# A change to a kernel

A Trainium2 kernel in raw Bass. Each change is traced through the code before it is run; then its result is given, and at the end why.

## The inputs

From the reference program:

~~~python
D_MODEL = 2048
BATCH = 1
SEQ = 512
DEPTH = 1
DEC_BATCH = 1
DEC_SEQ = 32
PAST_LEN = 128
CHUNK = 64
LEFT_CHUNKS = 8
WINDOW = LEFT_CHUNKS * CHUNK
BAND = (LEFT_CHUNKS + 1) * CHUNK
HEAD_DIM = 128
D_A = D_MODEL // 2
N_HEADS_A = D_A // HEAD_DIM
D_M = D_MODEL // 4
N_HEADS_M = D_M // HEAD_DIM
N_MEM = 256
D_RNN = D_MODEL // 4
N_RNN_BLOCKS = 8
RNN_BLOCK = D_RNN // N_RNN_BLOCKS
CONV_B = 4
LRU_C = 8.0
D_FF = 3 * D_MODEL
CONV_F = 3
REL_CLIP = 256
EPS = 1e-6
D_MIX = D_A + D_M + D_RNN
D_IN = 3 * D_A + D_M + 2 * D_RNN
SPLITS = (D_A, 2 * D_A, 3 * D_A, 3 * D_A + D_M, 3 * D_A + D_M + D_RNN)
NEG = -1e30
kernel_name = 'hybrid_stream_chunk_encoder'
~~~

The reference program's inputs, by name, type and shape:

~~~text
x_prompt: float32 [1, 512, 2048]
x_sample: float32 [1, 32, 2048]
cache_a_k: float32 [1, 1, 128, 8, 128]
cache_a_v: float32 [1, 1, 128, 8, 128]
cache_mem_k: float32 [1, 1, 256, 4, 128]
cache_mem_v: float32 [1, 1, 256, 4, 128]
cache_b_conv: float32 [1, 1, 3, 512]
state_b_h: float32 [1, 1, 512]
cache_f_conv: float32 [1, 1, 2, 12288]
mem_prompt: float32 [1, 256, 2048]
g_attn: float32 [1, 2048]
w_in: float32 [1, 2048, 4608]
g_q_a: float32 [1, 128]
g_k_a: float32 [1, 128]
rel_table: float32 [1, 8, 513]
g_q_m: float32 [1, 128]
g_k_m: float32 [1, 128]
g_mem: float32 [1, 2048]
w_mem_kv: float32 [1, 2048, 1024]
conv_b_w: float32 [1, 4, 512]
conv_b_b: float32 [1, 512]
w_rg_a: float32 [1, 8, 64, 64]
b_rg_a: float32 [1, 512]
w_rg_i: float32 [1, 8, 64, 64]
b_rg_i: float32 [1, 512]
lru_lambda: float32 [1, 512]
w_out: float32 [1, 2048, 2048]
g_ffn: float32 [1, 2048]
w_up: float32 [1, 2048, 12288]
conv_f_w: float32 [1, 3, 12288]
conv_f_b: float32 [1, 12288]
w_down: float32 [1, 6144, 2048]
~~~

## The kernel

This version passes the check below. Parts that the changes do not touch are left out, as marked.

~~~python
from contextlib import ExitStack
import concourse.bass as bass
from concourse import mybir
ALU = mybir.AluOpType
ACT = mybir.ActivationFunctionType
F32 = mybir.dt.float32
F32R = mybir.dt.float32r
P = 128
D = 2048
KT = D // P
SEQ, DEC = 512, 32
ROWS = SEQ + DEC
HALF = ROWS // 2
BODY = SEQ - HALF
N_MEM = 256
HA, HM = 8, 4
D_A, D_M, D_RNN = HA * P, HM * P, 512
RT = D_RNN // P
PAST = 128
# ... lines 20 to 28 left out
Q_TILES = SEQ // P
# ... lines 30 to 32 left out
U_MEM = 0
U_QX = U_MEM + 2 * HM
U_HEAD = U_QX + 2 * HM
U_GB = U_HEAD + 3 * HA
# ... lines 37 to 42 left out
FF_TILES = UP + KT
# ... lines 44 to 46 left out
for _name, _w in (("g_attn", KT), ("g_mem", KT), ("g_ffn", KT), ("g_q_a", 1), ("g_k_a", 1),
# ... lines 48 to 59 left out
N_X1ROWS = N_HEAD + 2 * HA
# ... lines 61 to 78 left out
def encoder(nc, xT, memT, cache_kT, cache_v, cache_mkT, cache_mv, params, rel_table, w_in,
            w_mem_kv, w_rg_a, w_rg_i, w_out, w_up, w_down,
            yT, kT_out, vT_out, mkT_out, mvT_out, b_conv_out, b_h_out, f_conv_out):
    with ExitStack() as ctx:
        def sb(name, shape, dt=F32):
            return ctx.enter_context(nc.sbuf_tensor(name, shape, dt))
        def sem(name):
            return ctx.enter_context(nc.semaphore(name))
# ... lines 87 to 95 left out
        rstd = sb("rstd", [P, 2, HALF])
# ... lines 97 to 114 left out
        vT = place(at, "vT", [P, ROWS])
        memk = place(at, "memk", [P, HM, N_MEM])
        memv = place(at, "memv", [P, HM, 2, P])
# ... lines 118 to 121 left out
        prob.append(place(at, "prob_s", [P, N_MEM]))
# ... lines 123 to 148 left out
        early = [t[:, c, 0:N_MEM] for t in (z, sq, sd) for c in range(2)]
        early += [vT[:, 0:N_MEM], vT[:, N_MEM:2 * N_MEM]]
# ... lines 151 to 153 left out
        spread, table = probT[0:HA, 0:EXT], probT[0:HA, EXT:EXT + 2 * REL + 1]
        slots = [ctx.enter_context(nc.psum_tensor(f"out{n}", [P, 2, 512], F32)) for n in range(4)]
        scores, flip = slots[2][:, 0, :], slots[2][:, 1, :]
        means = slots[3]
        ext_dram = nc.dram_tensor("bias_by_distance", [HA, EXT], F32, kind="Internal")
        skew_dram = nc.dram_tensor("bias_skewed", [HA, P, SEQ], F32, kind="Internal")
# ... lines 160 to 184 left out
        dve_step = sem("dve_step")
        act_step = sem("act_step")
        row_squares = sem("row_squares")
        sums_ready = sem("sums_ready")
        prepared = sem("prepared")
        lam_ready = sem("lam_ready")
        lam_exp = sem("lam_exp")
        squares = sem("squares")
        means_ready = sem("means_ready")
        roots_ready = sem("roots_ready")
        normed = sem("normed")
        scores_ready = sem("scores_ready")
        logits_ready = sem("logits_ready")
        exps_ready = sem("exps_ready")
        probs_ready = sem("probs_ready")
        flip_ready = sem("flip_ready")
        flip_read = sem("flip_read")
        k_out = sem("k_out")
        v_out = sem("v_out")
        mk_out = sem("mk_out")
        xb_ready = sem("xb_ready")
        b_tap = sem("b_tap")
        conv_ready = sem("conv_ready")
        gate_ready = sem("gate_ready")
        gate_open = sem("gate_open")
        decay_ready = sem("decay_ready")
        ratio_ready = sem("ratio_ready")
        scale_ready = sem("scale_ready")
        g_gelu = sem("g_gelu")
        mixed = sem("mixed")
        edges = sem("edges")
        up_ready = sem("up_ready")
        f_tap = sem("f_tap")
        gate_conv = sem("gate_conv")
        gate_gelu = sem("gate_gelu")
        h_ready = sem("h_ready")
        h_hi = sem("h_hi")
        h_lo = sem("h_lo")
        y_out = sem("y_out")
        small_out = sem("small_out")
        def col(name, n=0):
            if isinstance(n, int):
                return par[:, PAR[name] + n:PAR[name] + n + 1]
            return par[:, bass.ds(n + PAR[name], 1)]
        def halves(ap):
            return ap.rearrange("p (c n) -> p c n", c=2)
        def k_major(w):
            return w.rearrange("(k p) n -> p k n", p=P)
        def flips_before(a):
            return W_M + PER_M * a if a <= HM else W_A + PER_A * (a - HM)
        def keys(a, t):
            if a < HM:
                return N_MEM
            return (t + 1) * P if t < Q_TILES else PAST + DEC
        def probT_at(a, t):
            if a < HM:
                return t * N_MEM
# ... lines 242 to 247 stand in the diff
        def x_early(u):
            return {6: range(0, 6), 7: range(6, KT)}.get(u, range(0))
        def ff_order(g):
            order = []
            for j in range(GROUP):
                order += [("up", j, 0), ("up", j, 1)]
                if j == 0 and g > 0:
                    order += [("down", q, 0) for q in range(DOWN)]
            return order
        def apart(engine, more):
            if not isinstance(more, int):
                engine.sem_inc(set_apart, 1)
        class Chain:
            def __init__(self, engine, semaphore):
                self.engine, self.semaphore, self.n, self.more = engine, semaphore, 0, 0
            def link(self, instruction):
                self.n += 1
# ... lines 265 to 273 left out
        def _(sp):
            def load(u, src, more=0):
# ... lines 276 to 279 left out
                sp.dma_start(raw[:, u % 2, :].rearrange("p (k n) -> p k n", k=src.shape[1]),
                             src).then_inc(raw_loaded[u % 2], 16)
# ... lines 282 to 290 left out
            def m_past(m):
                if m == 0:
                    sp.wait_ge(sums_ready, 2)
                if m >= 2:
                    sp.wait_ge(flip_ready, flips_before(m - 1))
                load_past(m, cache_mkT[m],
                          cache_mv.rearrange("(c p) h d -> h p c d", p=P)[m])
            def head_loads(h, hr, flips=0, logits=0):
                sp.wait_ge(flip_ready, flips_before(HM + h - 1) + flips)
# ... lines 300 to 313 left out
            def store(dst, h, src, semaphore):
                out = dst[h] if isinstance(h, int) else dst[bass.ds(h, 1)].rearrange("o p n -> (o p) n")
                sp.dma_start(out, src).then_inc(semaphore, 16)
# ... lines 317 to 320 left out
            def store_v(h, hr, more=0):
                sp.wait_ge(tile_read, U_HEAD + PER_H * (h + 1) + PER_H * more)
                apart(sp, more)
                store(vT_out, hr, vT[:, :], v_out)
# ... lines 325 to 327 left out
            for n in range(4):
                sp.dma_start(rows[:, 4 * n:4 * n + 4, 0:N_MEM],
# ... lines 330 to 337 left out
            sp.wait_ge(xhi, KT)
            sp.wait_ge(xlo, KT)
            sp.wait_ge(sums_ready, 1)
            for n in range(4):
                sp.dma_start(rows[:, 4 * n:4 * n + 4, :],
                             k_major(xT)[:, 4 * n:4 * n + 4, :]).then_inc(x_in[n], 16)
                if n < 3:
                    load(5 + n, mem_w(5 + n))
            load(U_QX, in_w(3 * D_A))
            sp.wait_ge(rg_zeroed, 1)
            for g, w in enumerate((w_rg_a, w_rg_i)):
                for b in range(2):
                    half = slice(CHUNK * b, CHUNK * (b + 1))
                    sp.dma_start(rg[half, g, :, half],
                                 w.rearrange("(t b) i j -> b i t j", b=2)[b]).then_inc(gates_in, 16)
            sp.dma_start(par[:, n_early:], params[:, n_early:]).then_inc(conv_f_in, 16)
            def store_mem_k(n):
                sp.wait_ge(normed, N_MEMK + n + 1)
# ... lines 356 to 362 stand in the diff
            store_mem_k(3)
            for n in range(HM):
                store_mem_v(n)
            sp.wait_ge(ext_stored, 16)
            sp.dma_start(skew_dram.ap(), bass.AP(ext_dram, P - 1, [[EXT, HA], [-1, P], [1, SEQ]])
                         ).then_inc(skew_stored, 16)
            for m in range(1, HM):
                for n in range(2):
                    load(U_QX + 2 * m + n, in_w(3 * D_A + n * D_M + m * P))
                if m >= 1:
                    m_past(m - 1)
            sp.wait_ge(skew_stored, 16)
            def period(h, hr, i=0):
                u, more = U_HEAD + PER_H * h, 2 * PER_H * i
                load(u, in_w(hr * P), more)
                if h >= 1:
                    head_loads(h - 1, hr - 1, 2 * PER_A * i, 2 * TILES * i)
                if h >= 2:
# ... lines 381 to 393 left out
            head_loads(HA - 1, HA - 1)
            store_v(HA - 2, HA - 2)
            load(U_GB + 1, in_w(3 * D_A + D_M + D_RNN + P))
            load(U_GB + 2, in_w(3 * D_A + D_M + D_RNN + 2 * P))
            store_k(HA - 1, HA - 1)
            load(U_GB + 3, in_w(3 * D_A + D_M + D_RNN + 3 * P))
            store_v(HA - 1, HA - 1)
# ... lines 401 to 424 left out
                load(U_FF + 2 * j + 1, up_w(0, j, 1))
            with sp.Fori(0, NG - 1) as i:
                u = U_LOOP
                for j in range(GROUP):
                    for gate in range(2):
                        load(u, up_w(i + 1, j, gate), FF_PER * i)
                        u += 1
                    if j == 0:
                        for q in range(DOWN):
                            load(u, down_w(i, q), FF_PER * i)
                            u += 1
            for q in range(DOWN):
                load(U_LAST + q, down_w(NG - 1, q))
            sp.wait_ge(up_ready, 2 * FT)
            sp.dma_start(f_conv_out, f_last[:]).then_inc(small_out, 16)
            ends = [DOWN_TILES * q for q in range(DOWN)] + list(range(KT - DOWN_TILES + 2, KT + 1))
            for a, b in zip(ends, ends[1:]):
                sp.wait_ge(tile_read, tiles_through(U_LAST - 1) + b)
                sp.dma_start(k_major(yT)[:, a:b, :], rows[:, a:b, :]).then_inc(y_out, 16)
            sp.wait_ge(mk_out, 16 * HM)
            sp.wait_ge(k_out, 16 * HA)
            sp.wait_ge(v_out, 16 * (HM + HA))
            sp.wait_ge(small_out, 16 * 3)
            sp.wait_ge(y_out, 16 * (len(ends) - 1))
        @block.gpsimd
        def _(pool):
            chain = Chain(pool, pool_step)
            nc.gpsimd.memset(mean_rows[:], 1.0 / D).then_inc(consts, 1)
            nc.gpsimd.memset(mean_head[:], 1.0 / P).then_inc(consts, 1)
            nc.gpsimd.memset(eps[:], EPS).then_inc(consts, 1)
            nc.gpsimd.memset(zero[:], 0.0).then_inc(consts, 1)
            chain.link(nc.gpsimd.memset(ident[:], 0.0))
            nc.gpsimd.affine_select(out=ident[:], in_=ident[:], compare_op=ALU.not_equal, fill=1.0,
                                    base=0, pattern=[[-1, P]], channel_multiplier=1
                                    ).then_inc(consts, 1)
            nc.gpsimd.memset(rg[:], 0.0).then_inc(rg_zeroed, 1)
            nc.gpsimd.memset(xb[:, 0:CB - 1], 0.0).then_inc(consts, 1)
            def sum_squares(total, square, width, ready, squared=[]):
                for k in range(KT):
                    ready(k)
                    tile = rows[:, k, 0:width]
                    if k == 0:
                        chain.link(nc.gpsimd.tensor_tensor(total[:, 0:width], tile, tile, ALU.mult))
                        continue
                    if k < KT - len(squared):
                        term = square[:, 0:width]
# ... lines 471 to 473 left out
                    add = nc.gpsimd.tensor_tensor(total[:, 0:width], total[:, 0:width], term, ALU.add)
# ... lines 475 to 482 left out
            sum_squares(sum0, sq0, N_MEM, mem_ready, early)
            pool.wait_ge(sums_ready, 1)
            pool.wait_ge(means_ready, N_MEMROWS + 1)
            def x_ready(k):
                if k < KT - len(early_x):
                    pool.wait_ge(x_in[k // 4], 16)
                else:
                    pool.wait_ge(row_squares, len(early) + k - (KT - len(early_x)) + 1)
            sum_squares(sum0, sq0, ROWS, x_ready, early_x)
            def mask(h, i=0):
                pool.wait_ge(bias_in[h % 2], 16 * (h // 2 + 1) + 16 * i)
                apart(pool, i)
                nc.gpsimd.memset(bias[0:CHUNK, h % 2, SEQ - CHUNK:SEQ], MASKED).then_inc(bias_masked, 1)
            mask(0)
            with pool.Fori(0, 3) as i:
                mask(1, i)
                mask(2, i)
            mask(HA - 1)
            pool.wait_ge(flip_read, flips_before(HM + HA))
            pool.wait_ge(mixed, RT)
            pool.wait_ge(k_out, 16 * HA)
            pool.wait_ge(v_out, 16 * (HM + HA))
            pool.wait_ge(xlo, 4 * KT)
            sum_squares(sum1, sq1, ROWS, lambda k: pool.wait_ge(tile_read, U_OUT + k + 1))
            for n in range(2):
                nc.gpsimd.memset(upb[n][:, 0:CF - 1], 0.0).then_inc(edges, 1)
        @block.scalar
        def _(act):
            def hi(u, more=0, tiles=0):
                if u:
                    act.wait_ge(hi_split, u + more)
                act.wait_ge(raw_loaded[u % 2], 16 * (u // 2 + 1) + 8 * more)
                if u >= 2:
                    act.wait_ge(tile_ready, tiles_through(u - 2) + tiles)
                nc.scalar.copy(wh[:, u % 2, :], raw[:, u % 2, :]).then_inc(hi_split, 1)
            def split_rows(gain, first, end, ready, at=11, between=None, tiles=range(KT)):
                for k in tiles:
                    ready(k)
                    src, dst = rows[:, k, first:end], xh[:, k, first:end]
                    if gain is None:
                        nc.scalar.copy(dst, src).then_inc(xhi, 1)
                    else:
                        nc.scalar.mul(dst, src, col(gain, k)).then_inc(xhi, 1)
                    if between and k == at:
                        between()
            def square(n, u, more=0, tiles=0, width=ROWS):
                act.wait_ge(tile_read, u + 1 + tiles)
                act.wait_ge(means_ready, n + more)
                src, dst = (z[:], sq[:]) if width == ROWS else (z[:, 0, 0:width], sq[:, 0, 0:width])
                nc.scalar.activation(dst, src, ACT.Square).then_inc(squares, 1)
            def root(n, more=0, width=ROWS, out=sd):
# ... lines 534 to 536 left out
                if width == ROWS:
                    dst, src = out[:], means[:, :, 0:HALF]
                else:
                    dst, src = out[:, 0, 0:width], means[:, 0, 0:width]
                nc.scalar.activation(dst, src, ACT.Sqrt, bias=eps[:]).then_inc(roots_ready, 1)
# ... lines 542 to 547 left out
            def read_prob(a, t, more=0):
                w = flips_before(a) + (2 if a >= HM else 0) + t
                act.wait_ge(flip_ready, w + 1 + PER_A * more)
                at = probT_at(a, t)
                if t < Q_TILES:
                    n = keys(a, t)
                    nc.scalar.copy(probT[:, at:at + n], flip[:, 0:n]).then_inc(flip_read, 1)
                elif a < HM:
                    nc.scalar.copy(probT[:, at:at + 2 * DEC], flip[:, 0:2 * DEC]).then_inc(flip_read, 1)
                else:
                    chain.link(nc.scalar.copy(probT[:, at:at + DEC], flip[:, 0:DEC]))
                    nc.scalar.copy(probT[0:DEC, at + DEC:at + 2 * DEC],
                                   flip[0:DEC, DEC:2 * DEC]).then_inc(flip_read, 1)
            def read_v(h, s, more=0):
                act.wait_ge(flip_ready, flips_before(HM + h) + s + 1 + PER_A * more)
                if s == 0:
                    nc.scalar.copy(v_rows[:, 0:Q_TILES, :],
                                   flip.rearrange("p (t n) -> p t n", n=P)).then_inc(flip_read, 1)
                else:
                    nc.scalar.copy(v_rows[0:DEC, Q_TILES, :], flip[0:DEC, 0:P]).then_inc(flip_read, 1)
            def read_output(a, s, slot, more=0):
                w = flips_before(a + 1) - 2 + s
                act.wait_ge(flip_ready, w + 1 + PER_A * more)
                n, at = (SEQ, 0) if s == 0 else (DEC, SEQ)
                dst = rows[:, slot, at:at + n] if isinstance(slot, int) else \
                    rows[:, bass.ds(slot, 1), at:at + n].rearrange("p o n -> p (o n)")
                nc.scalar.copy(dst, flip[:, 0:n]).then_inc(flip_read, 1)
            def memory_head(m, beat):
                if beat == 8:
                    read_output(m, 1, HA + m)
                if beat == 7:
                    read_output(m, 0, HA + m)
# ... lines 580 to 614 left out
                                         ).then_inc(decay_ready, 1)
                if beat == 5:
                    act.wait_ge(ratio_ready, j + 1)
                    nc.scalar.activation(tan, tan, ACT.Sqrt, bias=zero[:]).then_inc(scale_ready, 1)
            def head_norm(beat, h, q_or_k, i=0):
                n = N_HEAD + 2 * h + q_or_k
                if beat == 0:
                    square(n, U_HEAD + PER_H * h + q_or_k, 4 * i, 2 * PER_H * i)
                else:
                    root(n, 4 * i)
            chain = Chain(act, act_step)
            act.wait_ge(consts, 6)
            act.wait_ge(params_in, 16)
            act.wait_ge(prepared, 1)
            nc.scalar.activation(lam[:, 1, :], lam[:, 0, :], ACT.Exp, scale=-1.0).then_inc(lam_exp, 1)
            hi(0)
            split_rows("g_mem", 0, N_MEM, lambda k: act.wait_ge(mem_in[k // 4], 16))
            hi(1)
# ... lines 633 to 638 stand in the diff
            hi(3)
            root(N_MEMROWS, width=N_MEM)
            for u in range(3, U_QX):
                hi(u + 1)
                for what, n in mem_steps(u):
# ... lines 644 to 666 stand in the diff
                    hi(u + 1)
                    for beat in range(4):
                        if beat == 0 and m >= 2:
                            memory_head(m - 2, 8)
                        recurrence(m - 1, beat)
                        memory_head(m - 1, beat)
                        recurrence(m - 1, beat, True)
                if m == 0:
                    hi(u + 2)
                    root(N_XROWS)
                square(N_QM + m, u)
                for beat in range(4, 8):
                    if beat == 5:
                        if m >= 1:
                            hi(u + 2)
                        root(N_QM + m)
                    if m >= 1:
                        recurrence(m - 1, beat)
                        memory_head(m - 1, beat)
            for beat in range(12):
                if beat in (4, 8):
                    head_norm(0, 0, beat // 4 - 1)
                if beat in (0, 5, 8):
                    hi(U_HEAD + 1 + beat // 4)
# ... lines 691 to 698 left out
            def period(h, hr, i=0):
                u, more = U_HEAD + PER_H * h, 2 * PER_H * i
                for beat in range(12):
                    if beat in (4, 8):
                        head_norm(0, h, beat // 4 - 1, i)
                    if beat % 4 == 0:
                        hi(u + 1 + beat // 4, more, more)
# ... lines 706 to 717 left out
            for beat in range(12):
                if beat % 4 == 0:
                    hi(U_GB + 1 + beat // 4)
                band_head(HA - 1, HA - 1, beat)
                if beat in (7, 11):
                    gelu_gate(beat // 4 - 1)
            hi(U_OUT)
            gelu_gate(2)
            def o_ready(k):
                if k == 0:
                    act.wait_ge(rows_used, 2)
                    act.wait_ge(flip_read, flips_before(HM + HA))
# ... lines 730 to 732 left out
                if k >= HA + HM:
                    act.wait_ge(mixed, k - HA - HM + 1)
            split_rows(None, 0, ROWS, o_ready, 11, lambda: hi(U_OUT + 1))
            for n in range(1, 4):
                hi(U_OUT + n + 1)
            with act.Fori(0, 2) as i:
                for n in range(4):
                    hi(U_OUT + 5 + n, 4 * i, 4 * i)
            for u in range(U_OUT + 13, U_FF + 1):
                hi(u)
# ... lines 743 to 748 left out
            split_rows("g_ffn", 0, ROWS, x1_ready, 11, lambda: hi(U_FF + 1))
            act.wait_ge(conv_f_in, 16)
            root(N_X1ROWS, out=sd1)
            def feed(g0, i=0, gr=0):
                order = ff_order(g0)
                u = U_FF if g0 == 0 else U_LOOP
                for pos, (kind, j, gate) in enumerate(order):
                    if g0 or pos:
                        hi(u + pos + 1, FF_PER * i, FF_TILES * i)
# ... lines 758 to 782 left out
            def write_h(g, i, j):
# ... lines 784 to 787 left out
                chain.link(nc.scalar.copy(hh[:, j, 0:SEQ], cv[0][:, 0:SEQ]))
                nc.scalar.copy(hh[:, j, SEQ:ROWS], cv[0][:, SEQ + CF - 1:]).then_inc(h_hi, 1)
# ... lines 790 to 795 left out
            hi(U_LAST + 1)
            for q in range(1, DOWN - 1):
                hi(U_LAST + q + 1)
        @block.vector
        def _(dve):
            chain = Chain(dve, dve_step)
            link = chain.link
            def lo(u, more=0):
                if u:
                    dve.wait_ge(lo_split, u + more)
                dve.wait_ge(hi_split, u + 1 + more)
                nc.vector.tensor_tensor(wl[:, u % 2, :], raw[:, u % 2, :],
                                        wh[:, u % 2, :].bitcast(F32), ALU.subtract).then_inc(lo_split, 1)
            def split_rows(count, gain, first, end, at=11, between=None, tiles=range(KT)):
                for k in tiles:
                    dve.wait_ge(xhi, count + k + 1)
                    src, high, dst = (t[:, k, first:end] for t in (rows, xh, xl))
                    if gain is None:
                        ins = nc.vector.tensor_tensor(dst, src, high.bitcast(F32), ALU.subtract)
                    else:
                        ins = nc.vector.scalar_tensor_tensor(dst, src, col(gain, k), high.bitcast(F32),
                                                             ALU.mult, ALU.subtract)
                    ins.then_inc(xlo, 1)
                    if between and k == at:
                        between()
            def psum(t):
                if t < U_QX:
                    return mem_bank(t)
                return slots[t % 2][:, :, 0:HALF]
            def read_z(u, n, more=0, norms=0, width=ROWS):
                dve.wait_ge(normed, n + norms)
                dve.wait_ge(tile_ready, u + 1 + more)
                if width == ROWS:
                    dst, src, r = z[:], psum(u), rstd[:]
                else:
# ... lines 831 to 845 stand in the diff
                if width == ROWS:
                    r, src = sd[:], z[:]
                    dst = halves(dst)
                else:
                    r, src = sd[:, 0, 0:width], z[:, 0, 0:width]
                link(nc.vector.reciprocal(r, r))
                nc.vector.scalar_tensor_tensor(dst, src, gain, r, ALU.mult, ALU.mult).then_inc(normed, 1)
            def row_factor(n, src, width=ROWS):
                dve.wait_ge(roots_ready, n + 1)
                dst, src = (rstd[:], src[:]) if width == ROWS else \
                    (rstd[:, 0, 0:width], src[:, 0, 0:width])
                nc.vector.reciprocal(dst, src).then_inc(normed, 1)
                dve.wait_ge(normed, n + 1)
            def logits(a, t, more=0):
                n, w = (P if t < Q_TILES else DEC), keys(a, t)
                dve.wait_ge(scores_ready, TILES * a + t + 1 + TILES * more)
                if a >= 1:
                    before = flips_before(a - 1) + (2 if a > HM else 0) + t + 1
                    dve.wait_ge(flip_ready, before + PER_A * more)
# ... lines 865 to 889 left out
            def recurrence(j, beat):
                def tap(k):
                    return col("conv_b_w", k * RT + j)
                if beat == 0:
                    u = U_QX + 2 * j + 1
                    dve.wait_ge(tile_ready, u + 1)
                    src = psum(u)
                    nc.vector.tensor_tensor(
                        xb[:, CB - 1:CB - 1 + HALF], src[:, 0, :], rstd[:, 0, :], ALU.mult)
                    nc.vector.tensor_tensor(
                        xb[:, CB - 1 + HALF:CB - 1 + SEQ], src[:, 1, 0:BODY], rstd[:, 1, 0:BODY], ALU.mult)
                    at = SEQ + 2 * (CB - 1)
                    nc.vector.tensor_tensor(xb[:, at:at + DEC], src[:, 1, BODY:HALF],
                                            rstd[:, 1, BODY:HALF], ALU.mult).then_inc(tile_read, 1)
# ... lines 904 to 909 left out
                if beat == 1:
                    dve.wait_ge(b_tap, j + 1)
                    dve.wait_ge(xb_ready, j + 1)
                    for k in range(CB - 2, -1, -1):
# ... lines 914 to 916 left out
                        ins = nc.vector.scalar_tensor_tensor(xc[:, SEQ:ROWS], xb[:, at:at + DEC],
                                                             tap(k), xc[:, SEQ:ROWS], ALU.mult, ALU.add)
                        if k:
                            link(ins)
                    ins.then_inc(conv_ready, 1)
# ... lines 922 to 929 left out
                if beat == 6:
                    dve.wait_ge(scale_ready, j + 1)
                    link(nc.vector.tensor_tensor(gi, gi, tan, ALU.mult))
                    out = rows[:, HA + HM + j, :]
# ... lines 934 to 949 left out
            lo(0)
            split_rows(0, "g_mem", 0, N_MEM)
            lo(1)
# ... lines 953 to 967 left out
            v.tensor_copy(spread[:, 0:flat], table[:, 2 * REL:2 * REL + 1].to_broadcast([HA, flat]))
            v.tensor_copy(spread[:, flat:EXT], table[:, 2 * REL:2 * REL - (EXT - flat):-1]
                          ).then_inc(spread_ready, 1)
            lo(2)
            lo(3)
            row_factor(N_MEMROWS, sd, N_MEM)
            for u in range(3, U_QX):
                for step, (what, n) in enumerate(mem_steps(u)):
                    if what == "k":
                        read_z(n, N_MEMK + n, width=N_MEM)
                    else:
                        read_v(HM + n, n, width=N_MEM)
                    if step == 0:
                        lo(u + 1)
                    if what == "k":
                        normalise(N_MEMK + n, memk[:, n, :], col("g_k_m"), width=N_MEM)
                split_rows(KT, "g_attn", N_MEM, ROWS, tiles=x_early(u))
            split_rows(2 * KT, "g_attn", 0, N_MEM, tiles=range(KT // 4))
            read_v(U_QX - 1, HM - 1, width=N_MEM)
            split_rows(2 * KT, "g_attn", 0, N_MEM, 11, lambda: lo(U_QX + 1), range(KT // 4, KT))
            for m in range(HM):
                u = U_QX + 2 * m
                if m >= 1:
                    for beat in range(4):
                        recurrence(m - 1, beat)
                        if beat == 0:
                            lo(u + 1)
                        head(m - 1, beat)
                if m == 0:
                    lo(u + 2)
# ... lines 998 to 1010 stand in the diff
                    if beat in (4, 8):
                        read_z(u + beat // 4 - 1, N_HEAD + 2 * h + beat // 4 - 1, more, 4 * i)
                    if h == 0:
                        recurrence(HM - 1, beat)
                    if beat in ((0, 4, 8) if h else (0, 5, 8)):
                        lo(u + 1 + beat // 4, more)
                    if beat == 0 and h >= 1:
                        read_v(u - 1, HM + h - 1, more, 2 * i)
                    if beat == 6:
                        dve.wait_ge(scores_ready, TILES * (a + 1) + 2 * TILES * i)
                        normalise(N_HEAD + 2 * h, qT[:, :], scale_q[:, 0:1], 4 * i)
                    if beat == 10:
                        if h >= 1:
                            dve.wait_ge(k_out, 16 * h + 32 * i)
                        normalise(N_HEAD + 2 * h + 1, kT[:, :], col("g_k_a"), 4 * i)
                    head(a, beat, 2 * i)
            period(0)
# ... lines 1028 to 1033 left out
            def read_g(j):
# ... lines 1035 to 1037 left out
                v.tensor_tensor(z[:], psum(U_GB + j), rstd[:], ALU.mult
                                ).then_inc(tile_read, 1)
            def mix_g(j):
                dve.wait_ge(g_gelu, j + 1)
                out = halves(rows[:, HA + HM + j, :])
                v.tensor_tensor(out, z[:], out, ALU.mult).then_inc(mixed, 1)
                dve.wait_ge(mixed, j + 1)
            for beat in range(12):
                if beat % 4 == 0:
                    lo(U_GB + 1 + beat // 4)
                if beat == 0:
                    read_v(U_GB - 1, HM + HA - 1)
                head(HM + HA - 1, beat)
# ... lines 1051 to 1054 left out
            lo(U_OUT)
# ... lines 1056 to 1060 left out
            split_rows(3 * KT, None, 0, ROWS, KT // 2 - 1, last_gate, range(KT // 2))
            split_rows(3 * KT, None, 0, ROWS, 11, lambda: lo(U_OUT + 1), range(KT // 2, KT))
            def add_mix(m, mm, more=0):
# ... lines 1064 to 1069 left out
                v.tensor_tensor(x, psum(t), x, ALU.add).then_inc(tile_read, 1)
            for m in range(3):
                lo(U_OUT + m + 2)
# ... lines 1073 to 1077 left out
            with dve.Fori(0, 3) as i:
                for n in range(4):
                    lo(U_OUT + 5 + n, 4 * i)
                    add_mix(3 + n, 4 * i + 3 + n, 4 * i)
            split_rows(4 * KT, "g_ffn", 0, ROWS, tiles=range(KT // 2))
            add_mix(KT - 1, KT - 1)
            dve.wait_ge(tile_read, U_FF)
            split_rows(4 * KT, "g_ffn", 0, ROWS, 11, lambda: lo(U_FF + 1), range(KT // 2, KT))
# ... lines 1086 to 1088 left out
            def up_tile(g, i, gr, t, unit, held):
# ... lines 1090 to 1094 left out
                src = slots[t % 4]
# ... lines 1096 to 1098 left out
                v.tensor_tensor(body, src[:, :, 0:BODY], rstd[:, :, 0:BODY], ALU.mult)
                v.tensor_tensor(tail, src[:, :, BODY:HALF], rstd[:, :, BODY:HALF], ALU.mult
# ... lines 1101 to 1114 left out
                last = v.scalar_tensor_tensor(out[:], buf[:, 0:up_w - 2], col("conv_f_w", tile),
# ... lines 1116 to 1135 left out
            def feed(g0, i=0, gr=0):
                order = ff_order(g0)
                u = U_FF if g0 == 0 else U_LOOP
                for pos, (kind, q, _) in enumerate(order):
                    if g0 or pos:
                        lo(u + pos + 1, FF_PER * i)
# ... lines 1142 to 1156 left out
            lo(U_LAST + 1)
            for q in range(DOWN):
                if 0 < q < DOWN - 1:
                    lo(U_LAST + q + 1)
                add_down(U_LAST + q, q)
        @block.tensor
        def _(pe):
            mm = nc.tensor.matmul
            def products(out, weights, high, low, first, last):
                w_high, w_low = weights
                for c, (dst, hs, ls) in enumerate(zip(out, high, low)):
                    mm(dst, w_high, hs, start=first, stop=False)
                    mm(dst, w_high, ls, start=False, stop=False)
                for c, (dst, hs) in enumerate(zip(out, high)):
                    ins = mm(dst, w_low, hs, start=False, stop=last)
                return ins
            def unit(u, between=lambda beat: None, more=0, first=None, width=ROWS, tiles=None, bank=None,
# ... lines 1174 to 1176 left out
                tiles = more if tiles is None else tiles
                slot = slots[t % 2] if bank is None else slots[bank]
                reuse = 4 if t < U_QX or t >= U_FF + 2 else 2
                if t >= reuse:
                    pe.wait_ge(tile_read, t - reuse + 1 + tiles)
                n = [(0, width)] if width < HALF else [(0, HALF), (HALF, ROWS)]
                out = [slot[:, c, 0:b - a] for c, (a, b) in enumerate(n)]
                if width < HALF:
                    out = [mem_bank(t)]
                w = [buf[:, u % 2, :].rearrange("p (k n) -> p k n", k=KT) for buf in (wh, wl)]
                for k in range(KT):
                    if first is not None:
                        pe.wait_ge(xlo, first + k + 1)
                    ins = products(out, [x[:, k, :] for x in w], [xh[:, k, a:b] for a, b in n],
                                   [xl[:, k, a:b] for a, b in n], k == 0, k == KT - 1)
                    if k == KT // 2 - 1 and stage_ends:
                        ins.then_inc(rows_used, 1)
                    if k == KT - 1:
                        ins.then_inc(tile_ready, 1)
                    if k % 4 == 3:
                        between(k // 4)
            def mean(n, matrix, square, more=0, width=ROWS):
                if n > 0:
                    pe.wait_ge(roots_ready, n + more)
                if width < ROWS:
                    mm(means[:, 0, 0:width], matrix[:], square[:, 0:width],
                       start=True, stop=True).then_inc(means_ready, 1)
                    return
                for c in range(2):
                    ins = mm(means[:, c, 0:HALF], matrix[:], square[:, c * HALF:(c + 1) * HALF],
                             start=True, stop=True)
                ins.then_inc(means_ready, 1)
            def flat(ap):
                return ap.rearrange("p c n -> p (c n)")
            def head_mean(n, count, more=0, width=ROWS):
                pe.wait_ge(squares, count + more)
                mean(n, mean_head, flat(sq[:]), more, width)
            def score(a, t, more=0):
# ... lines 1215 to 1224 left out
                if t < Q_TILES:
                    key = memk[:, a, :] if a < HM else kT[:, 0:keys(a, t)]
                    ins = mm(scores[:, 0:keys(a, t)], q[:, t * P:(t + 1) * P], key, start=True, stop=True)
                elif a < HM:
                    ins = mm(scores[0:DEC, 0:N_MEM], q[:, SEQ:ROWS], cached, start=True, stop=True)
                else:
                    mm(scores[0:DEC, 0:PAST], q[:, SEQ:ROWS], cached[:, 0:PAST], start=True, stop=True)
                    ins = mm(scores[0:DEC, PAST:PAST + DEC], q[:, SEQ:ROWS], kT[:, SEQ:ROWS],
                             start=True, stop=True)
                ins.then_inc(scores_ready, 1)
            def flip_free(w, more=0):
                if w:
                    pe.wait_ge(flip_read, w + more)
            def turn(dst, src):
                n = src.shape[0]
                return nc.tensor.transpose(dst, src, ident[0:n, 0:n])
            def flip_prob(a, t, more=0):
                w = flips_before(a) + (2 if a >= HM else 0) + t
                pe.wait_ge(probs_ready, TILES * a + t + 1 + TILES * more)
                flip_free(w, PER_A * more)
                if t < Q_TILES:
                    for c in range(keys(a, t) // P):
                        ins = turn(flip[:, c * P:(c + 1) * P], prob[t][:, c * P:(c + 1) * P])
                else:
                    apart(pe, more)
                    turn(flip[:, 0:DEC], prob[t][0:DEC, 0:P])
                    n = P if a < HM else DEC
                    ins = turn(flip[0:n, DEC:2 * DEC], prob[t][0:DEC, P:P + n])
                ins.then_inc(flip_ready, 1)
            def flip_memory(m):
# ... lines 1255 to 1261 stand in the diff
                flip_free(flips_before(HM + h) + s, PER_A * more)
                if s == 0:
                    for t in range(Q_TILES):
                        ins = turn(flip[:, t * P:(t + 1) * P], vT[:, t * P:(t + 1) * P])
                else:
                    ins = turn(flip[0:DEC, 0:P], vT[:, SEQ:ROWS])
                ins.then_inc(flip_ready, 1)
            def output(a, s, more=0):
                flip_free(flips_before(a + 1) - 2 + s, PER_A * more)
                if s == 0:
                    for t in range(Q_TILES):
                        n = keys(a, t) // P
                        for c in range(n):
                            value = memv[:, a, c, :] if a < HM else v_rows[:, c, :]
                            at = probT_at(a, t) + c * P
                            ins = mm(flip[:, t * P:(t + 1) * P], value, probT[:, at:at + P],
                                     start=c == 0, stop=c == n - 1)
                else:
                    at = probT_at(a, Q_TILES)
                    mm(flip[:, 0:DEC], past[:, a % 2, 2, :], probT[:, at:at + DEC], start=True, stop=False)
                    if a < HM:
                        ins = mm(flip[:, 0:DEC], past[:, a % 2, 3, :], probT[:, at + DEC:at + 2 * DEC],
                                 start=False, stop=True)
                    else:
                        ins = mm(flip[:, 0:DEC], v_rows[0:DEC, Q_TILES, :],
                                 probT[0:DEC, at + DEC:at + 2 * DEC], start=False, stop=True)
                ins.then_inc(flip_ready, 1)
# ... lines 1289 to 1305 left out
            def gate(j, n):
# ... lines 1307 to 1310 left out
                for c in range(2):
                    ins = mm(means[:, c, 0:HALF], rg[:, n, j, :], xc[:, c * HALF:(c + 1) * HALF],
                             start=True, stop=True)
                ins.then_inc(gate_ready, 1)
            pe.wait_ge(consts, 6)
            def mem_between(u):
                def between(beat):
                    if u == 2 and beat == 1:
                        pe.wait_ge(sums_ready, 1)
                        mean(N_MEMROWS, mean_rows, sum0, width=N_MEM)
                    for n, (what, m) in enumerate(mem_steps(u)):
                        if beat != (2, 3)[n]:
                            continue
                        if what == "k":
                            head_mean(N_MEMK + m, m + 1, width=N_MEM)
# ... lines 1326 to 1328 left out
            for u in range(U_QX):
                unit(u, mem_between(u), width=N_MEM, first=0 if u == 0 else None,
                     stage_ends=u == U_QX - 1)
            pe.wait_ge(gates_in, 16 * 4)
            for m in range(HM):
                u = U_QX + 2 * m
# ... lines 1335 to 1383 left out
            for j in range(RT):
                unit(U_GB + j, lambda beat, j=j: band_head(HA - 1, 4 * j + beat),
# ... lines 1386 to 1391 left out
            pe.wait_ge(flip_read, flips_before(HM + HA))
            def down(u, i=0):
# ... lines 1394 to 1396 left out
                for n in range(DOWN_TILES):
# ... lines 1398 to 1400 left out
                    for k in range(GROUP):
                        parts = [[x[:, k, c * HALF:(c + 1) * HALF] for c in range(2)] for x in (hh, hl)]
                        ins = products(out, [x[:, k, n * P:(n + 1) * P] for x in w], *parts,
                                       k == 0, k == GROUP - 1)
                    ins.then_inc(tile_ready, 1)
            def feed(g0, i=0):
                u = U_FF if g0 == 0 else U_LOOP
                for pos, (kind, j, _) in enumerate(ff_order(g0)):
# ... lines 1409 to 1420 left out
                    unit(u + pos, between, FF_PER * i, first=4 * KT if t == U_FF else None,
                         tiles=FF_TILES * i, bank=t % 4)
# ... lines 1423 to 1428 left out
            for k in range(GROUP):
                pe.wait_ge(h_lo, GROUP * (NG - 1) + k + 1)
                parts = [[x[:, k, c * HALF:(c + 1) * HALF] for c in range(2)] for x in (hh, hl)]
                for n in range(DOWN_TILES):
# ... lines 1433 to 1435 left out
                    ins = products(out, [x[:, k, n * P:(n + 1) * P] for x in w], *parts,
                                   k == 0, k == GROUP - 1)
                    if k == GROUP - 1:
                        ins.then_inc(tile_ready, 1)
# ... lines 1440 to 1443 left out
_OUTS = [("yT", (D, ROWS)), ("kT", (HA, P, ROWS)), ("vT", (HA, P, ROWS)), ("mkT", (HM, P, N_MEM)),
         ("mvT", (HM, P, N_MEM)), ("b_conv", (P, RT, 2 * (CB - 1))), ("b_h", (P, RT, 2)),
         ("f_conv", (P, 2 * FT, 4))]
def kernel(**inputs):
# ... lines 1448 to 1452 left out
    def tiles(x):
# ... lines 1454 to 1458 left out
    parts = [tiles(a["g_attn"][0]), tiles(a["g_mem"][0]), tiles(a["g_ffn"][0]),
             tiles(a["g_q_a"][0]), tiles(a["g_k_a"][0]), tiles(a["g_q_m"][0]), tiles(a["g_k_m"][0]),
             tiles(a["conv_b_w"][0]), tiles(a["conv_b_b"][0]), tiles(a["b_rg_a"][0]),
             tiles(a["b_rg_i"][0]), tiles(a["lru_lambda"][0]), tiles(a["state_b_h"][0, 0]),
             past(a["cache_b_conv"][0, 0]), tiles(a["conv_f_w"][0]), tiles(a["conv_f_b"][0]),
# ... lines 1464 to 1501 left out
~~~

## The check

Each version is built for the chip and then run in the instruction-level simulator with its race detector on. The run must end, and the outputs must be finite and agree with the reference within bounds. A version can fail by a data race, a semaphore race, a deadlock, NaN or inf, wrong values, a read of memory that it has not written, or a refusal by the build. The simulator fills memory that was never written with NaN and refuses most reads of bytes that still belong to an earlier tile. The race detector takes semaphore waits and drains, with what follows from them, as order. Queue order serves between TensorE's matmuls and transposes, except in the row-tile case below; on another engine it does not order a compute instruction's write after an earlier compute instruction's read, whatever the distance. It also counts as data races, when nothing orders them, two engines on one PSUM bank and 32-partition quadrant, reads included; two matmuls from different row tiles of one tiling mode into one bank and quadrant; and two Pool instructions in which different Q7 cores both read or both write the same 16 partitions, the cores being counted from each operand's start partition. A wait on an engine's compute instruction covers its earlier compute instructions. Most reads of SBUF or PSUM bytes last written under another tensor's name are refused, padding included.

## Change 1, to the kernel above

~~~diff
--- before.py
+++ after.py
@@ -242,6 +242,8 @@
             return t * (t + 1) // 2 * P
         def mem_bank(t):
             return slots[t % 2][:, t // 2 % 2, 0:N_MEM]
+        def mem_vT(n):
+            return vT[:, n % 2 * N_MEM:(n % 2 + 1) * N_MEM]
         def mem_steps(u):
             return {3: [("k", 0)], 4: [("k", 1)], 5: [("k", 2)], 6: [("k", 3), ("v", 0)],
                     7: [("v", 1), ("v", 2)]}.get(u, [])
@@ -356,7 +358,7 @@
                 sp.dma_start(mkT_out[n], memk[:, n, :]).then_inc(mk_out, 16)
             def store_mem_v(n):
                 sp.wait_ge(tile_read, HM + n + 1)
-                sp.dma_start(mvT_out[n], vT[:, 0:N_MEM]).then_inc(v_out, 16)
+                sp.dma_start(mvT_out[n], mem_vT(n)).then_inc(v_out, 16)
             for n in range(3):
                 store_mem_k(n)
             load(U_QX + 1, in_w(3 * D_A + D_M))
@@ -633,6 +635,10 @@
             for n, term in enumerate(early):
                 nc.scalar.activation(term, rows[:, KT - len(early) + n, 0:N_MEM], ACT.Square
                                      ).then_inc(row_squares, 1)
+            def read_mem_v(n):
+                act.wait_ge(flip_ready, n + 1)
+                nc.scalar.copy(memv[:, n], flip[:, 0:N_MEM].rearrange("p (c n) -> p c n", c=2)
+                               ).then_inc(flip_read, 1)
             def x_ready(k):
                 act.wait_ge(x_in[k // 4], 16)
             hi(2)
@@ -644,23 +650,23 @@
                     if what == "k":
                         square(N_MEMK + n, n, width=N_MEM)
                         root(N_MEMK + n, width=N_MEM)
-                    else:
-                        act.wait_ge(flip_ready, n + 1)
-                        nc.scalar.copy(memv[:, n], flip[:, 0:N_MEM].rearrange("p (c n) -> p c n", c=2)
-                                       ).then_inc(flip_read, 1)
-                split_rows("g_attn", N_MEM, ROWS, x_ready, tiles=x_early(u))
+                tiles = x_early(u)
+                split_rows("g_attn", N_MEM, ROWS, x_ready, tiles=tiles[:6])
+                if u in (6, 7):
+                    read_mem_v(u - 6)
+                split_rows("g_attn", N_MEM, ROWS, x_ready, tiles=tiles[6:])
             def x_again_ready(k):
                 if k == 0:
                     act.wait_ge(rows_used, 1)
                 if k == KT // 2:
                     act.wait_ge(tile_ready, U_QX)
-            split_rows("g_attn", 0, N_MEM, x_again_ready, 11, lambda: hi(U_QX + 1))
+            split_rows("g_attn", 0, N_MEM, x_again_ready, tiles=range(KT // 4))
+            read_mem_v(2)
+            split_rows("g_attn", 0, N_MEM, x_again_ready, 11, lambda: hi(U_QX + 1), range(KT // 4, KT))
             for n, term in enumerate(early_x):
                 nc.scalar.activation(term, rows[:, KT - len(early_x) + n, :], ACT.Square
                                      ).then_inc(row_squares, 1)
-            act.wait_ge(flip_ready, HM)
-            nc.scalar.copy(memv[:, HM - 1], flip[:, 0:N_MEM].rearrange("p (c n) -> p c n", c=2)
-                           ).then_inc(flip_read, 1)
+            read_mem_v(HM - 1)
             for m in range(HM):
                 u = U_QX + 2 * m
                 if m >= 1:
@@ -831,15 +837,16 @@
                     dst, src, r = z[:, 0, 0:width], psum(u), rstd[:, 0, 0:width]
                 nc.vector.tensor_tensor(dst, src, r, ALU.mult).then_inc(tile_read, 1)
             def read_v(u, v, more=0, more_v=0, width=ROWS):
-                if v:
-                    dve.wait_ge(v_out, 16 * v + 16 * more_v)
-                    flips = v if v <= HM else flips_before(v - 1) + 2
+                before = v if v >= HM else v - 1
+                if before > 0:
+                    dve.wait_ge(v_out, 16 * before + 16 * more_v)
+                    flips = before if v <= HM else flips_before(v - 1) + 2
                     dve.wait_ge(flip_ready, flips + PER_A * more_v)
                 dve.wait_ge(tile_ready, u + 1 + more)
                 if width == ROWS:
                     dst, src, r = halves(vT[:, :]), psum(u), rstd[:]
                 else:
-                    dst, src, r = vT[:, 0:width], psum(u), rstd[:, 0, 0:width]
+                    dst, src, r = mem_vT(v), psum(u), rstd[:, 0, 0:width]
                 nc.vector.tensor_tensor(dst, src, r, ALU.mult).then_inc(tile_read, 1)
             def normalise(n, dst, gain, more=0, width=ROWS):
                 dve.wait_ge(roots_ready, n + 1 + more)
@@ -998,13 +1005,13 @@
                     row_factor(N_XROWS, sd)
                 read_z(u, N_QM + m)
                 for beat in range(4, 8):
-                    if beat == 5 and m >= 1:
-                        lo(u + 2)
                     if beat == 6:
                         normalise(N_QM + m, q_m[m % 2], scale_q[:, 1:2])
                     if m >= 1:
                         recurrence(m - 1, beat)
                         head(m - 1, beat)
+                        if beat == 5:
+                            lo(u + 2)
             def period(h, i=0):
                 u, more, a = U_HEAD + PER_H * h, 2 * PER_H * i, HM + h - 1
                 for beat in range(12):
@@ -1255,7 +1262,7 @@
                 pe.wait_ge(tile_read, HM + m + 1)
                 flip_free(m)
                 for c in range(2):
-                    ins = turn(flip[:, c * P:(c + 1) * P], vT[:, c * P:(c + 1) * P])
+                    ins = turn(flip[:, c * P:(c + 1) * P], mem_vT(m)[:, c * P:(c + 1) * P])
                 ins.then_inc(flip_ready, 1)
             def flip_v(h, s, more=0):
                 pe.wait_ge(tile_read, U_HEAD + PER_H * (h + 1) + PER_H * more)
~~~

### Trace

1. The hunks in order.
 - `mem_vT(n)`: a new view, columns 0:256 of `vT` for even n and 256:512 for odd n.
 - `store_mem_v`: the DMA source becomes `mem_vT(n)`; waits and `v_out` increments are unchanged.
 - ScalarE `read_mem_v(n)`: the old flip wait, copy into `memv` and `flip_read` increment as a function.
 - ScalarE mem loop: the v copies leave `mem_steps` and go between slices of `x_early(u)`. Copy 2 goes after four tiles of the second split, and copy 3 keeps its place.
 - DVE `read_v`: `before = v if v >= HM else v - 1` replaces v in the waits on `v_out` and `flip_ready`; the destination is `mem_vT(v)`.
 - DVE m loop: `lo(u + 2)` moves from before the beat-5 recurrence and head to after them.
 - PE `flip_memory`: reads `mem_vT(m)`.

2. Bounds and legality. `vT` is `[P, ROWS]` with ROWS = 544. Views 0 to 3 are 0:256, 256:512, 0:256, 256:512, all inside the row. `mem_vT(m)[:, c*P:(c+1)*P]` gives two 128-column slices for the transpose, as before. `tiles[:6]` slices a Python range: u=6 gives 0..5 then empty; u=7 gives 6..11 then 12..15; other u give an empty range. The x tiles 0..15 are each still split once. In the second split, range(4) then range(4, 16) also covers each tile once, and `k == 11` still fires `hi(U_QX + 1)`.

3. Who else uses the second half of `vT`? `early` has `vT[:, N_MEM:2 * N_MEM]` as a square term: ScalarE writes it and Pool reads it in the first `sum_squares`. Could the DVE write of v1 land before Pool's read? PE runs `pe.wait_ge(sums_ready, 1)` before `mean(N_MEMROWS, ...)`, ScalarE takes the root, and the DVE does `row_factor(N_MEMROWS, sd, N_MEM)`, which waits for `roots_ready`, before any `read_v`. That chain follows Pool's sum and both halves are free. The later `early_x` definition is left out; its terms are ROWS wide.

4. Write-after-read on `vT` within the memory heads. v0 writes half 0 and v1 half 1, so no waits are needed between them. For v2, before = 1, so the waits are `v_out >= 16` and `flip_ready >= 1`. For v3, before = 2: `v_out >= 32`, `flip_ready >= 2`. Head 0 calls with v = 4: before = 4, `v_out >= 64`, `flip_ready >= 4`. For v > 4 the numbers equal the old ones. `flip_ready >= 1` covers PE's read of v0, and `>= 2` that of v1. The PE side is ordered. The DMA side rests on whether `v_out >= 16` means that store 0 has ended.

5. The ScalarE moves and deadlock. Copy 0 at u=6 waits for `flip_ready` 1. PE's `flip_memory(0)` waits for `tile_read` 5. The DVE makes that after k3 in u=6, with no `v_out` wait for v = 0. Copy 1 at u=7 waits for `flip_ready` 2. That flip needs `tile_read` 6 and `flip_read` 1, and copy 0 is earlier on ScalarE. Copy 2 follows `x_again_ready(0)`, that is `rows_used` 1, which unit 7 posts at k=7. Flip 2 needs `tile_read` 7 and `flip_read` 2, both earlier. Before copy 2 only tiles 0..3 are split, so the `tile_ready` 8 wait at k=8 comes after it. The call placing the flips on PE is left out; no cycle shows in the printed lines.

6. Can the SP reach store 0 in time for v2? Before it stand `load(U_QX + 1)`, unit 9, whose raw slot held unit 7, and `store_mem_k(3)`. The DVE does `lo(7)` in u=6 step 0 and `normalise` of k3 right after, both before v0. So the SP passes, and `v_out` reaches 16 without needing v2.

7. The moved `lo(u + 2)`. The condition `m >= 1` is kept by nesting. The conversion now follows `recurrence(m - 1, 5)` and `head(m - 1, 5)`. Does either wait for PE work behind unit u+2? The printed PE pattern places a head's beats inside earlier units' `between`, and ScalarE's `hi(u + 2)` does not move. The bodies for beat 5 are left out; the printed lines show no cycle.

8. Now `v_out` as a counter. SP: `for n in range(HM): store_mem_v(n)`, each with `sp.wait_ge(tile_read, HM + n + 1)` and then a DMA adding 16. In the old code `read_v(n)` waited for `v_out >= 16 * n` before writing, and only that write raised `tile_read` to HM+n+1. So store n could not be issued until stores 0..n-1 had ended: one store in flight at a time.

9. In the new code v1 waits for neither `v_out` nor a flip. The DVE does v0 (`tile_read` 5), then v1 in u=7 step 0 (`tile_read` 6), then `lo(8)`, then v2 with `dve.wait_ge(v_out, 16)`. The SP may issue store 0 at 5 and store 1 at 6, with nothing waiting for store 0 between them. Is store 1 ordered after the `v_out >= 16` wait? Its trigger, `tile_read` 6, precedes that wait on the DVE, so no. Is it ordered after store 0's end? The SP waits only on `tile_read`; no printed line orders it.

10. So increments from two DMAs can meet the wait for 16, for example 8 engines of store 0 and 8 of store 1. The Trainium skill's DMA page describes this case: a DMA's 16 is made of single increments from engines that finish independently, and two DMAs in flight on one semaphore let a threshold pass before the first has landed. The same page says that sharing a queue gives no completion order. The v2 write to half 0 can then overtake store 0's read of it. A loaded SP is no help: if it is late, both stores go out back to back.

11. The second instance: v3 waits for `v_out >= 32`, while `tile_read` 7 from v2 has already released store 2. Stores 1 and 2 can be in flight together, and store 2's increments can fill in for store 1's. The wait for 64 at head 0 is the full sum of four stores and closes. Final waits on `v_out` are totals as well.

12. Is there another line that separates these? `raw_loaded[u % 2]`, `bias_in[h % 2]` and `x_in[n]` hold one semaphore per slot or chunk; `v_out` alone now serves two stores with intermediate thresholds. `mk_out` and `small_out` are waited on only as totals.

13. Weighing. Bounds, `vT` ownership, PE reads and the ScalarE order close on printed lines. What stays open is `v_out`: a wait for 16 with two unordered DMAs able to feed it, and again at 32. This holds by structure on every schedule and is met at the wait itself. The data race on half 0 of `vT` follows from it. The forecast is a semaphore race on `v_out`; the remaining doubt is whether the checker credits DMAs of one queue with finishing in order.

Verdict before the run: it fails with a semaphore race (chance of passing: 24 in 100).

### Result

The version failed with a semaphore race.

~~~text
SemaphoreRace: DVE (I-2379) waits for semaphore $155 v_out >= 16, which can be met by SP (I-146) (incremented it to 16) and also by SP (I-148) (incremented it to 32): on hardware the wait may pass after either.
~~~

## Trying a fix

Steps 9 and 10 found this: the DVE's `v_out >= 16` is v2's wait, and the SP increments to 16 and 32 are stores 0 and 1. A wait in `store_mem_v` must order each store after its predecessor; it also closes step 11 and keeps both halves.

~~~diff
--- before.py
+++ after.py
@@ -359,4 +359,6 @@
             def store_mem_v(n):
                 sp.wait_ge(tile_read, HM + n + 1)
+                if n:
+                    sp.wait_ge(v_out, 16 * n)
                 sp.dma_start(mvT_out[n], mem_vT(n)).then_inc(v_out, 16)
             for n in range(3):
~~~

Store n now starts only after stores 0 to n-1 have delivered 16 * n, so the increments of store 1 follow those counted by the wait for 16, and store 2's follow those counted for 32. The DVE can still write v1 without waiting for store 0. The SP waits only for stores already issued, so no cycle appears. The remaining risk is a second fault in left-out lines, such as the beat-5 bodies around the moved `lo(u + 2)`. Chance of passing: 88 in 100.

The patched version passed the check.

The run confirms that waiting for `16 * n` before store n clears the message and shows no second fault; the patched version was not run on a chip. The patch cures the fault. It gives up having two memory v stores in flight, although neighbouring stores read different halves, and it holds back the SP's later work until store n-1 ends. The DVE's write of v1 still needs no store. The moved `lo(u + 2)` passed only with the rest. One semaphore per half would be another mend and would let both stores stay in flight.

## Why change 1 failed

A wait for a count is sound when a further increment is ordered after the wait, or after the increments that it counted. The message reports a wait that either of two stores can meet, and the Trainium skill's DMA page says why that is unsafe on a chip. Before the change `read_v(n)` waited for `v_out >= 16 * n` before writing `vT`, and the `tile_read` of that write released store n, so one store was in flight at a time. A chip could now overwrite half 0 of `vT` while store 0 still reads it (not run).

The trace in hindsight. Steps 8 to 10 decided it. The result settles step 13's doubt, "whether the checker credits DMAs of one queue with finishing in order", for this wait on `v_out`: here it does not. The second instance in step 11, the wait for 32, is in no message; in the patched version store 2 waits for stores 0 and 1, which closes it too. Step 12's "`v_out` alone now serves two stores with intermediate thresholds" stands if it is read as two stores in flight at once, but the step leaves out `k_out`, which also has an intermediate threshold, `dve.wait_ge(k_out, 16 * h + 32 * i)`, and serves one store at a time as far as printed lines show. Step 13 says that the ScalarE order closes "on printed lines", which is too much, since step 5 leaves the place of the PE's flip calls open. Steps 5 and 7 rested on left-out lines for the PE calls and the beat-5 bodies; the patched version's pass shows no deadlock there.

To carry over. When a buffer written and stored through one DMA semaphore is split into two halves, check each wait for an intermediate count: every store that it does not count must be ordered after the wait, or after the stores that it counts. If it is ordered after neither, either store can meet the wait.
